# A change to a kernel

A Trainium2 kernel in Tile. Each change is traced through the code before it is run; then its result is given, and at the end why.

## The inputs

From the reference program:

~~~python
D_MODEL = 1024
BATCH = 1
SEQ = 1024
DEPTH = 2
GRID_W = 64
CTX_LEN = 256
N_EVEN = (DEPTH + 1) // 2
N_ODD = DEPTH // 2
EPS = 1e-6
CHUNK = 64
HA = 8
DKA = 64
DVA = 64
WA = HA * DVA
HB = 8
PB = 64
D_INNER = HB * PB
N_GROUPS = 2
D_STATE = 128
CONV_W = 5
XBC_DIM = D_INNER + 2 * N_GROUPS * D_STATE
REC_SPLITS = (HA * DKA, HA * DKA, HA * DKA, WA, WA, D_INNER, D_INNER, N_GROUPS * D_STATE, N_GROUPS * D_STATE, HB, HB)
IN_COLS = 3 * HA * DKA + 2 * WA + 2 * D_INNER + 2 * N_GROUPS * D_STATE + 2 * HB
H_C = 8
NOPE = 128
ROPE = 64
VH = 128
Q_LORA = 384
KV_LORA = 256
ROPE_THETA = 10000.0
Q_BLOCK = 128
ATTN_SCALE = 1.0 / math.sqrt(NOPE + ROPE)
N_EXPERTS = 16
EXPERT_FF = 1024
CAP_FACTOR = 2
kernel_name = 'hybrid_hgrn2_ssd_mla_ecmoe_diffusion'
~~~

The reference program's inputs, by name, type and shape:

~~~text
x: float32 [1, 1024, 1024]
c: float32 [1, 1024]
ctx: float32 [1, 256, 1024]
c_ctx: float32 [1024]
w_mod: float32 [2, 1024, 6144]
b_mod: float32 [2, 6144]
norm_mix: float32 [2, 1024]
norm_ffn: float32 [2, 1024]
norm_out: float32 [1024]
w_in: float32 [1, 1024, 4112]
w_out_rec: float32 [1, 1024, 1024]
conv_w: float32 [1, 5, 1024]
conv_b: float32 [1, 1024]
lb_gamma: float32 [2, 2, 512]
dt_bias: float32 [1, 2, 8]
a_log: float32 [1, 2, 8]
d_skip: float32 [1, 8]
hgrn_norm: float32 [1, 512]
mamba_norm: float32 [1, 512]
w_dq: float32 [1, 1024, 384]
q_norm: float32 [1, 384]
w_uq: float32 [1, 384, 1536]
w_dkv: float32 [1, 1024, 256]
kv_norm: float32 [1, 256]
w_ukv: float32 [1, 256, 2048]
w_kr: float32 [1, 1024, 64]
w_o: float32 [1, 1024, 1024]
w_router: float32 [2, 1024, 16]
w_gate: float32 [2, 16, 1024, 1024]
w_up: float32 [2, 16, 1024, 1024]
w_down: float32 [2, 16, 1024, 1024]
~~~

## The kernel

This version passes the check below. Parts that the changes do not touch are left out, as marked.

~~~python
import math
from contextlib import ExitStack
import numpy as np
import concourse.bass as bass
import concourse.tile as tile
from concourse import mybir
from concourse.masks import make_identity
F32 = mybir.dt.float32
F32R = mybir.dt.float32r
I32 = mybir.dt.int32
U32 = mybir.dt.uint32
U8 = mybir.dt.uint8
BF16 = mybir.dt.bfloat16
AF = mybir.ActivationFunctionType
OP = mybir.AluOpType
AX = mybir.AxisListType
PSUM = bass.MemoryType.PSUM
D = 1024
KT = 8
TC = 256
TL = 1024
T = TC + TL
NT = T // 128
# ... lines 24 to 29 stand in the diff
        self.scratch = scratch
    def bcast_rows(self, ap_row, n, parts=128):
        return bass.AP(tensor=ap_row.tensor, offset=ap_row.offset, ap=[[0, parts], [1, n]])
    def mm3(self, out, a, b, first, last, skip=False):
        mm = self.nc.tensor.matmul
        mm(out, a[0], b[0], start=first, stop=False, skip_group_check=skip)
        mm(out, a[0], b[1], start=False, stop=False, skip_group_check=skip)
        mm(out, a[1], b[0], start=False, stop=last, skip_group_check=skip)
# ... lines 38 to 40 left out
    def rstd(self, pool, ss, n, width):
        nc = self.nc
        v = pool.tile([128, n], F32, name="rs_v", bufs=3)
        nc.vector.tensor_scalar(v, ss, 1.0 / width, EPS, op0=OP.mult, op1=OP.add)
        r = pool.tile([128, n], F32, name="rs_r", bufs=3)
        nc.gpsimd.tensor_tensor(r, v, self.mhalf[:, :n], op=OP.pow)
        return r
    def constants(self):
        nc, io = self.nc, self.io
        c = self.c = self.ctx.enter_context(self.tc.tile_pool(name="consts", bufs=1))
        self.ident = c.tile([128, 128], F32, name="ident")
        make_identity(nc, self.ident)
        self.mhalf = c.tile([128, 32], F32, name="mhalf")
        nc.vector.memset(self.mhalf, -0.5)
# ... lines 55 to 68 left out
        nc, io = self.nc, self.io
# ... lines 70 to 90 left out
        nc, io = self.nc, self.io
# ... lines 92 to 106 left out
    def gla_constants(self, pool):
        nc, io = self.nc, self.io
# ... lines 109 to 117 left out
        self.zero = pool.tile([128, 32], F32, name="zero")
# ... lines 119 to 123 left out
        nc, io = self.nc, self.io
# ... lines 125 to 135 left out
    def mod_round(self, l, r, pool, psum, ptag, wtile=None, column=False):
        nc, io = self.nc, self.io
        ps = psum.tile([128, 512], F32, name="mod", tag=ptag)
        small = dict(tag="wraw", bufs=2) if pool is self.wp else dict(bufs=1)
        bm = pool.tile([128, 512], F32, name="bm", **small)
        b = io["b_mod"]
        nc.gpsimd.dma_start(bm, bass.AP(tensor=b.tensor, offset=b.offset + l * 6 * D + 2048 * r,
                                        ap=[[512, 4], [0, 32], [1, 512]]))
        for k in range(KT):
            w = wtile() if wtile else pool.tile([128, 2048], F32, name="wm", bufs=3)
            nc.sync.dma_start(w, io["w_mod"][l, 128 * k:128 * k + 128, 2048 * r:2048 * r + 2048])
# ... lines 147 to 158 stand in the diff
            src = p.rearrange("p (c j r) -> p j c r", c=4, r=32)
            dst = self.modT[l].rearrange("p (v i j c) -> p v i j c", v=2, i=2, c=4)
            for i in range(2):
                for v in range(2):
                    nc.vector.tensor_copy(dst[:, v, i], src[:, 2 * v:2 * v + 2, :, i])
                nc.vector.scalar_tensor_tensor(self.G[l][:, i, :], self.modT[l][:, 16 + 8 * i:24 + 8 * i], 1.0,
                                               self.gnT[:, 8 * l:8 * l + 8], op0=OP.add, op1=OP.mult)
    def a_transposed(self, l, groups, load, pool, psum, ahi, alo, ptag="tp", base=0):
        nc = self.nc
        for i, tiles in groups:
            xs = []
            n = len(tiles)
            ss = pool.tile([128, n], F32, name="ss", bufs=2)
            for j, t in enumerate(tiles):
# ... lines 173 to 175 left out
                nc.scalar.activation(junk, x, AF.Square, accum_out=ss[:, j:j + 1])
                xs.append(x)
            r = self.rstd(pool, ss, n, D)
            for j in range(n):
                nc.vector.tensor_scalar(xs[j], xs[j], r[:, j:j + 1], None, op0=OP.mult)
            for k in range(KT):
# ... lines 182 to 187 left out
                nc.vector.tensor_scalar(a[:, :w], p[:, :w], self.G[l][:, i, k:k + 1],
                                        self.modT[l][:, 8 * i + k:8 * i + k + 1], op0=OP.mult, op1=OP.add)
                self.split(ahi[:, k, o], alo[:, k, o], a[:, :w])
    def first_input(self, pool, psum, wp, wtile):
        nc = self.nc
        raw = pool.tile([128, KT, T], F32, name="xnt")
        groups = ((1, [0, 1]), (0, [2, 3, 4, 5]), (0, [6, 7, 8, 9]))
        for i, tiles in groups:
            n = len(tiles)
            o = slice(128 * tiles[0], 128 * tiles[0] + 128 * n)
            xs = []
            ss = pool.tile([128, n], F32, name="ss", bufs=2)
            for j, t in enumerate(tiles):
# ... lines 201 to 203 left out
                nc.scalar.activation(junk, x, AF.Square, accum_out=ss[:, j:j + 1])
                xs.append(x)
            r = self.rstd(pool, ss, n, D)
            for j in range(n):
                nc.vector.tensor_scalar(xs[j], xs[j], r[:, j:j + 1], None, op0=OP.mult)
            for k in range(KT):
                p = psum.tile([128, 512], F32, name="tp", tag="tp", bufs=2)
# ... lines 211 to 217 stand in the diff
                nc.vector.tensor_scalar(raw[:, k, o], raw[:, k, o], self.G[0][:, i, k:k + 1],
                                        self.modT[0][:, 8 * i + k:8 * i + k + 1], op0=OP.mult, op1=OP.add)
                self.split(self.ahi[:, k, o], self.alo[:, k, o], raw[:, k, o])
# ... lines 221 to 224 left out
    def wslot(self, wp, n, dt=F32R):
        return wp.tile([128, n], dt, name="w", tag="w", bufs=4)
    def token_major(self, kind, half, wp, psum):
        nc = self.nc
        w_in = self.io["w_in"][0].rearrange("(k p) n -> p k n", p=128)
        j = "igz".index(kind)
        col = 1536 + 512 * j + 256 * half
        hi = self.wslot(wp, KT * 256).rearrange("p (k n) -> p k n", n=256)
        lo = self.wslot(wp, KT * 256).rearrange("p (k n) -> p k n", n=256)
        for q in range(4):
            raw = wp.tile([128, 2, 256], F32, name="wraw", bufs=2)
            ks = slice(2 * q, 2 * q + 2)
            nc.sync.dma_start(raw, w_in[:, ks, col:col + 256])
            self.split(hi[:, ks, :], lo[:, ks, :], raw)
        for t in range(NT):
            ps = psum.tile([128, 512], F32, name="mm", tag="mm")
            o = slice(128 * t, 128 * t + 128)
# ... lines 242 to 247 stand in the diff
                nc.vector.tensor_mul(tm, ps[:, :256], tm)
            nc.gpsimd.dma_start(self.igz[2 * half:2 * half + 2, :, t, 128 * j:128 * j + 128]
                                .rearrange("c p n -> p c n"), tm.rearrange("p (c n) -> p c n", c=2))
    def raw_steps(self, wp, psum):
        nc = self.nc
        w = self.wslot(wp, 2 * KT * 16).rearrange("p (j k n) -> p j k n", j=2, n=16)
        raw = wp.tile([128, KT, 16], F32, name="draw", tag="wraw", bufs=2)
        nc.sync.dma_start(raw, self.io["w_in"][0].rearrange("(k p) n -> p k n", p=128)[:, :, 4096:4112])
        self.split(w[:, 0], w[:, 1], raw)
        ps = psum.tile([128, 512], F32, name="mm", tag="mm")
        for t in range(NT):
            o = slice(128 * t, 128 * t + 128)
# ... lines 260 to 265 stand in the diff
        n16 = [128, NT, 16]
        dt = self.dt
        tmp = self.slot("sp").rearrange("p (j t h) -> p j t h", t=NT, h=16)
        w = lambda name: tmp[:, ("sp_u", "sp_w", "sp_d", "sp_l", "sp_r").index(name)]
        nc.vector.tensor_add(dt, dt, self.dtb[:, None, :].to_broadcast(n16))
# ... lines 271 to 273 left out
        nc.vector.tensor_scalar(w1, u, 1.0, None, op0=OP.add)
# ... lines 275 to 280 left out
        nc.vector.scalar_tensor_tensor(l, d, 0.0, l, op0=OP.is_gt, op1=OP.mult)
        nc.vector.scalar_tensor_tensor(d, d, 0.0, u, op0=OP.is_equal, op1=OP.mult)
        nc.vector.tensor_add(l, l, d)
        nc.vector.scalar_tensor_tensor(dt, dt, 0.0, l, op0=OP.max, op1=OP.add)
# ... lines 285 to 287 left out
        nc.vector.scalar_tensor_tensor(self.la, dt, -1.0, self.alog[:, None, :].to_broadcast(n16),
                                       op0=OP.mult, op1=OP.mult)
        nc.vector.tensor_scalar(self.lndt, dt, 1e-37, None, op0=OP.max)
        nc.scalar.activation(self.lndt, self.lndt, AF.Ln)
        self.dt2 = pool.tile([128, NT, 8], F32, name="dt2")
        nc.vector.tensor_add(self.dt2, dt[:, :, 0:8], dt[:, :, 8:16])
        ps = psum.tile([128, 2, 512], F32, name="sA", tag="sA")[:, 0]
        for j, m in enumerate((self.le, self.ge, self.gt, self.lt, self.ones, self.ones)):
            nc.tensor.matmul(ps[:, 80 * j:80 * j + 80].rearrange("p (t h) -> p t h", h=8), m,
                             self.la[:, :, 8 * (j % 2):8 * (j % 2) + 8], start=True, stop=True)
        self.ex = pool.tile([128, 3, 2, NT, 8], F32, name="ex")
        nc.scalar.activation(self.ex.rearrange("p a d t h -> p (a d t h)"), ps[:, :480], AF.Exp)
        for d in range(2):
            nc.vector.tensor_mul(self.ex[:, 1, d], self.ex[:, 1, d], dt[:, :, 8 * d:8 * d + 8])
    def project_t(self, wp, psum, col, evac):
        nc = self.nc
        w_in = self.io["w_in"][0].rearrange("(k p) n -> p k n", p=128)
        w = self.wslot(wp, 2 * KT * 128).rearrange("p (j k n) -> p j k n", j=2, n=128)
        hi, lo = w[:, 0], w[:, 1]
        for q in range(2):
            raw = wp.tile([128, 4, 128], F32, name="craw", tag="wraw", bufs=2)
            ks = slice(4 * q, 4 * q + 4)
            nc.sync.dma_start(raw, w_in[:, ks, col:col + 128])
            self.split(hi[:, ks, :], lo[:, ks, :], raw)
        for o, n in GROUPS:
            ps = psum.tile([128, 512], F32, name="mm", tag="mm")
# ... lines 314 to 324 stand in the diff
            nc.vector.memset(u[:, lo_:hi_], 0.0)
# ... lines 326 to 332 stand in the diff
            s = o if o == 0 else o + 4
            nc.vector.tensor_scalar(y, u[:, s:s + n], w(0), None, op0=OP.mult)
# ... lines 335 to 348 stand in the diff
            p = psum.tile([128, 512], F32, name="tp", tag="tp")
            o = slice(128 * b, 128 * b + 128)
            for j, src in enumerate((*xt, bt)):
# ... lines 352 to 359 stand in the diff
        x_of = lambda b: xtok[b // 5][:, b % 5, :]
        hs = slice(4 * g, 4 * g + 4)
        h64 = lambda ap: ap.rearrange("p (h v) -> p h v", v=64)
        head = lambda ap: ap[:, :, None].to_broadcast([128, 4, 64])
        two = lambda: psum.tile([128, 2, 512], F32, name="sA", tag="sA")
        def gained(d, b, p):
            xw = work.tile([128, 256], F32, name="xw", bufs=2)
            nc.vector.tensor_mul(h64(xw), h64(x_of(b)), head(self.ex[:, 1, d, b, hs]))
            nc.tensor.matmul(p, btok[:, b, :], xw, start=True, stop=True)
        def update(d, b, s_in, s_out, p):
            if s_in is None:
# ... lines 371 to 374 left out
        sb_of = lambda b: sb[b // 5][:, b % 5, :]
        order = [1, 0] + list(range(9, 1, -1))
        for j0 in range(0, NT - 1, 3):
# ... lines 378 to 388 stand in the diff
            nc.tensor.matmul(pc, bt[:, o], ct[:, o], start=True, stop=True)
            cb = work.tile([128, 128], F32, name="cb", bufs=2)
            nc.vector.tensor_mul(cb, pc, self.offd)
            dg = work.tile([128, 1], F32, name="dg", bufs=2)
            jk = work.tile([128, 128], F32, name="jk", tag="L", bufs=4)
            nc.vector.scalar_tensor_tensor(jk, pc, 1.0, self.ident, op0=OP.mult, op1=OP.mult, accum_out=dg)
# ... lines 395 to 400 stand in the diff
                    nc.scalar.activation(L, lm, AF.Copy, scale=self.la[:, b, q:q + 1])
                    nc.vector.scalar_tensor_tensor(L, self.ident, self.lndt[:, b, q:q + 1], L, op0=OP.mult, op1=OP.add)
                    nc.tensor.matmul(pd[:, 128 * h:128 * h + 128], L, wm, start=(d == 0), stop=(d == 1))
# ... lines 404 to 417 stand in the diff
            for d in range(2):
                if st[d] is not None:
                    nc.tensor.matmul(p[:, 0, 256 * d:256 * d + 256], ct[:, o], st[d], start=True, stop=True)
            if b < NT - 1:
# ... lines 422 to 425 left out
            if b < NT - 1:
# ... lines 427 to 430 left out
            nc.vector.tensor_mul(h64(y), h64(x_of(b)), head(co))
            nc.vector.tensor_add(y, y, py)
            for d in range(2):
                if st[d] is not None:
# ... lines 435 to 439 left out
            else:
# ... lines 441 to 443 left out
                nc.sync.dma_start(z.rearrange("p (c n) -> p c n", n=128),
                                  self.igz[:, :, b, 256:384].rearrange("c p n -> p c n"))
                nc.vector.tensor_mul(yf[:, :256], yf[:, :256], z[:, :256])
                nc.vector.tensor_mul(yf[:, 256:], y, z[:, 256:])
                ss = work.tile([128, 1], F32, name="yss", bufs=2)
                nc.scalar.activation(z, yf, AF.Square, accum_out=ss)
# ... lines 450 to 469 stand in the diff
        res = []
        for d, k in enumerate(ks):
            lb = lambda j: self.lb[:, j, 4 * d + c:4 * d + c + 1]
            b = self.slot(f"b{d}")
            nc.scalar.activation(b, k, AF.Ln, scale=lb(1), bias=lb(0))
            nc.vector.tensor_scalar(k, k, lb(2), lb(1), op0=OP.mult, op1=OP.add)
            if d == 0:
                nc.vector.tensor_tensor_scan(b, self.reset, b, 0.0, op0=OP.mult, op1=OP.add)
                ref, last = 32, 63
            else:
                nc.vector.tensor_tensor_scan(b[:, ::-1], self.reset, b[:, ::-1], 0.0, op0=OP.mult, op1=OP.add)
                ref, last = 31, 0
            ga = work.tile([128, 3, 20], F32, name=f"ga{d}", bufs=2)
            br = work.tile([128, 20], F32, name="br", bufs=2)
            nc.vector.tensor_copy(br, b[:, ref:T:64])
            nc.vector.tensor_sub(ga[:, 0], b[:, last:T:64], br)
            nc.vector.tensor_copy(ga[:, 1], b[:, last:T:64])
            nc.vector.tensor_copy(ga[:, 2], br)
            nc.scalar.activation(ga, ga, AF.Exp)
            nc.vector.tensor_sub(c64(b), c64(b), br[:, :, None].to_broadcast([128, 20, 64]))
            for o, n in GROUPS:
                e = work.tile([128, 512], F32, name="e", bufs=2)
                nc.scalar.activation(e[:, :n], b[:, o:o + n], AF.Exp, scale=-1.0)
                nc.vector.tensor_mul(k[:, o:o + n], k[:, o:o + n], e[:, :n])
            nc.scalar.activation(b, b, AF.Exp)
# ... lines 495 to 514 stand in the diff
                ro = slice(64 * (n % 2), 64 * (n % 2) + 64)
                for h in range(2):
# ... lines 517 to 524 stand in the diff
                    s2 = work.tile([128, 64], F32, name=f"vs{d}", bufs=2)
                    nc.vector.scalar_tensor_tensor(s2, s, ga[:, 1, n:n + 1], w, op0=OP.mult, op1=OP.add)
# ... lines 527 to 539 stand in the diff
                lo_ = slice(128 * blk + 64 * (j // 2), 128 * blk + 64 * (j // 2) + 32)
                hi_ = slice(lo_.start + 32, lo_.start + 64)
                both = slice(lo_.start, hi_.stop)
# ... lines 543 to 545 left out
                    parts = ((32, 32, 0, hi_), (0, 32, 1, lo_), (96, 32, 1, hi_), (64, 32, None, lo_))
                so = slice(128 * blk + 32 * j, 128 * blk + 32 * j + 32)
                for h in range(2):
# ... lines 549 to 567 stand in the diff
                ops = []
                for half in range(2):
                    n = 2 * blk + half
# ... lines 571 to 601 stand in the diff
        return t
    def out_weights(self, pool, w):
# ... lines 604 to 610 left out
    def mod_rows(self, l, i, pool):
# ... lines 612 to 616 left out
        nc.vector.scalar_tensor_tensor(g, g, 1.0, nf, op0=OP.add, op1=OP.mult)
        return m2, g, sh
    def residual(self, l, rows, o, x_src, x_dst, h_dst, pool):
# ... lines 620 to 628 left out
        ss = pool.tile([128, 1], F32, name="rss", bufs=2)
        nc.scalar.activation(h, xm, AF.Square, accum_out=ss)
# ... lines 631 to 638 left out
        for half in range(2):
# ... lines 640 to 700 left out
    def experts(self, l, routes, hs, xs, m5s, ring, pool, psum):
        nc, io = self.nc, self.io
# ... lines 703 to 709 left out
        def prep(e):
            xg = pool.tile([128, D], F32, name="xg", bufs=2)
            gather(hs[0], routes[0][0][:, e:e + 1], xg)
            xt = [pool.tile([128, KT, 128], F32R, name=f"xt{j}", bufs=2) for j in range(2)]
# ... lines 714 to 730 left out
        def gate_up(e, half, q, x, acc, cg):
            xt, xct = x
# ... lines 733 to 817 left out
    def tail(self, l, w_out, fetch, streams):
        tc, nc, io = self.tc, self.nc, self.io
        with tc.tile_pool(name=f"m{l}c", bufs=1, reuse_waits="tile") as mc, \
                tc.tile_pool(name=f"m{l}r", bufs=1, reuse_waits="tile") as ring:
            aff = [mc.tile([NE, n], F32, name=f"aff{n}") for n in (TL, TC)[:len(streams)]]
            with tc.tile_pool(name=f"m{l}m", bufs=1, reuse_waits="tile") as pool, \
                    tc.tile_pool(name=f"m{l}p", bufs=1, space=PSUM, reuse_waits="tile") as psum:
# ... lines 825 to 847 left out
            with tc.tile_pool(name=f"m{l}x", bufs=1, reuse_waits="tile") as pool, \
                    tc.tile_pool(name=f"m{l}q", bufs=1, space=PSUM, reuse_waits="tile") as psum:
# ... lines 850 to 863 left out
        for half in range(2):
# ... lines 865 to 878 left out
    def rope(self, pool, out, x, cs, n):
# ... lines 880 to 883 left out
        for ax in range(2):
# ... lines 885 to 887 left out
            t1, t2 = t[0][:, :, ax, :], t[1][:, :, ax, :]
# ... lines 889 to 894 left out
    def split_weight(self, pool, name, src, shape, bufs=1, view=None):
        raw = pool.tile(shape, F32, name=name + "r", bufs=bufs)
        dst = raw if view is None else view(raw)
# ... lines 898 to 904 left out
        nc, io = self.nc, self.io
# ... lines 906 to 936 left out
    def latent_tile(self, lat, t, acc, gains, cs, wqr, pool, psum):
# ... lines 938 to 942 left out
        ss = pool.tile([128, 2], F32, name="lss", bufs=2)
# ... lines 944 to 980 left out
    def attention(self, lat, pool, psum):
        nc, io = self.nc, self.io
# ... lines 983 to 987 left out
        for hp in range(4):
# ... lines 989 to 998 left out
            for h in (2 * hp, 2 * hp + 1):
# ... lines 1000 to 1027 left out
                for qp in range(4):
                    pt = [pool.tile([128, NT, 256], F32R, name=f"pt{j}", bufs=2) for j in range(2)]
                    for half in range(2):
                        q = slice(256 * qp + 128 * half, 256 * qp + 128 * half + 128)
                        s = psum.tile([128, 3, 512], F32, name="s", tag="s", bufs=2)
                        for b, o, n in ((0, 0, 512), (1, 512, 512), (2, 1024, 256)):
                            ks = slice(o, o + n)
# ... lines 1035 to 1060 left out
                    o = pool.tile([128, 256], F32, name="oh", bufs=2)
                    nc.scalar.activation(o, p[:, :256], AF.Copy)
                    nc.gpsimd.dma_start(self.od[h, :, 256 * qp:256 * qp + 256], o)
    def layer1(self):
        tc = self.tc
        with tc.tile_pool(name="l1c", bufs=1, reuse_waits="tile") as pc:
# ... lines 1067 to 1070 left out
            with tc.tile_pool(name="l1a", bufs=1, reuse_waits="tile") as pool, \
                    tc.tile_pool(name="l1p", bufs=1, space=PSUM, reuse_waits="tile") as psum:
                self.latents(lat, pool, psum)
            with tc.tile_pool(name="l1h", bufs=1, reuse_waits="tile") as pool, \
                    tc.tile_pool(name="l1s", bufs=1, space=PSUM, reuse_waits="tile") as psum:
                self.attention(lat, pool, psum)
    def final_norm(self):
        nc = self.nc
        with self.tc.tile_pool(name="fin", bufs=1, reuse_waits="tile") as pool:
            g = self.row_const(pool, "no", self.io["norm_out"])
            for t in range(8):
# ... lines 1082 to 1085 left out
                ss = pool.tile([128, 1], F32, name="fss", bufs=4)
# ... lines 1087 to 1110 left out
    def _layer0(self, stop):
        tc, nc = self.tc, self.nc
        self.igz = self.scratch("igz", [4, 128, NT, 384])
        self.y0 = self.scratch("y0", [T, 256])
        self.ocat = self.scratch("ocat", [T, D])
        with tc.tile_pool(name="l0a", bufs=1) as pa, \
                tc.tile_pool(name="l0ps", bufs=1, space=PSUM) as psum:
            class PS:
                def tile(_, shape, dt, name=None, tag=None, bufs=2):
                    return psum.tile(shape, dt, name=name, tag=tag, bufs=2)
            ps = PS()
            self.ahi = pa.tile([128, KT, T], F32R, name="ahi")
            self.alo = pa.tile([128, KT, T], F32R, name="alo")
            self.dt = pa.tile([128, NT, 16], F32, name="dt")
# ... lines 1125 to 1182 stand in the diff
    ang = np.stack([pos // 64, pos % 64], 1).astype(np.float32)[:, :, None] * inv
    return np.concatenate([np.cos(ang).reshape(TL, 32), np.sin(ang).reshape(TL, 32)], 1).astype(np.float32)
_INS = ["x", "c", "ctx", "c_ctx", "w_mod", "b_mod", "norm_mix", "norm_ffn", "norm_out", "w_in", "w_out_rec",
        "conv_w", "conv_b", "lb_gamma", "dt_bias", "a_log", "d_skip", "hgrn_norm", "mamba_norm", "w_dq", "q_norm",
        "w_uq", "w_dkv", "kv_norm", "w_ukv", "w_kr", "w_o", "w_router", "w_gate", "w_up", "w_down"]
def kernel(**inputs):
    import concourse.bacc as _bacc
    from concourse.bass_utils import run_bass_kernel_spmd as _run
    nc = _bacc.Bacc("TRN2", target_bir_lowering=False, num_devices=1)
    arrays, io = {}, {}
    for name in _INS:
        a = np.ascontiguousarray(inputs[name])
        arrays[f"in_{name}"] = a
        io[name] = nc.dram_tensor(f"in_{name}", a.shape, mybir.dt.from_np(a.dtype), kind="ExternalInput").ap()
    arrays["rope"] = rope_table()
    io["rope"] = nc.dram_tensor("rope", (TL, 64), F32, kind="ExternalInput").ap()
    out = nc.dram_tensor("out", (1, TL, D), F32, kind="ExternalOutput").ap()
    with tile.TileContext(nc) as tc:
        Kernel(tc, io, out, lambda name, shape, dt=F32: tc.dram_tile(shape, dt, name=name)).build()
    r = _run(nc, [arrays], core_ids=[0])
    return r.results[0]["out"]
~~~

## The check

Each version is built for the chip and then run in the instruction-level simulator with its race detector on. The run must end, and the outputs must be finite and agree with the reference within bounds. A version can fail by a data race, a semaphore race, a deadlock, NaN or inf, wrong values, a read of memory that it has not written, or a refusal by the build. The simulator fills memory that was never written with NaN and refuses most reads of bytes that still belong to an earlier tile. Tile gives a tile its slot at its first write; tiles of one tag take their slots in the order in which the code first writes them, while other ready work may be reordered; a deadlock over slots is found when the kernel is built.

## Change 1, to the kernel above

~~~diff
--- before.py
+++ after.py
@@ -24,6 +24,30 @@
 EPS = 1e-6
 NE = 16
 GROUPS = ((0, 256), (256, 512), (768, 512))
+class Beside:
+    def __init__(self):
+        self.queue, self.ended = [], set()
+    def add(self, name, gen):
+        self.queue.append((name, gen))
+    def step(self):
+        name, gen = self.queue[0]
+        for us in gen:
+            return us
+        self.queue.pop(0)
+        self.ended.add(name)
+        return 0.0
+    def run(self, us):
+        while us > 0 and self.queue:
+            us -= self.step()
+    def until(self, name):
+        while name not in self.ended:
+            self.step()
+    def drain(self):
+        while self.queue:
+            self.step()
+    def cover(self, chain):
+        for us in chain:
+            self.run(us)
 class Kernel:
     def __init__(self, tc, io, out, scratch):
         self.tc, self.nc, self.io, self.out = tc, tc.nc, io, out
@@ -147,12 +171,14 @@
             for j in range(4):
                 nc.tensor.matmul(ps[32 * j:32 * j + 32, :], self.sT[:, k, :], w[:, 512 * j:512 * j + 512],
                                  start=(k == 0), stop=(k == KT - 1), skip_group_check=True)
+            yield 1.0
         mv = pool.tile([128, 512], F32, name="mv", **small)
         nc.vector.tensor_add(mv, ps, bm)
         for i in range(2):
             dst = self.mods[l, i, 2048 * r:2048 * r + 2048].rearrange("(j f) -> j f", f=512)
             nc.gpsimd.dma_start(dst, mv[i::32, :])
         if column:
+            yield 1.0
             p = psum.tile([128, 512], F32, name="tp", tag="tp", bufs=2)
             for c in range(4):
                 nc.tensor.transpose(p[:, 128 * c:128 * c + 128], mv[:, 128 * c:128 * c + 128], self.ident)
@@ -211,7 +237,8 @@
                 for j in range(n):
                     nc.tensor.transpose(p[:, 128 * j:128 * j + 128], xs[j][:, 128 * k:128 * k + 128], self.ident)
                 nc.scalar.activation(raw[:, k, o], p[:, :128 * n], AF.Copy)
-        self.mod_round(0, 0, pool, psum, "mm", wtile, column=True)
+        for _ in self.mod_round(0, 0, pool, psum, "mm", wtile, column=True):
+            pass
         for i, tiles in groups:
             o = slice(128 * tiles[0], 128 * tiles[0] + 128 * len(tiles))
             for k in range(KT):
@@ -242,6 +269,7 @@
             for k in range(KT):
                 self.mm3(ps[:, :256], (self.ahi[:, k, o], self.alo[:, k, o]), (hi[:, k, :], lo[:, k, :]),
                          k == 0, k == KT - 1)
+                yield 0.33
             tm = wp.tile([128, 256], F32, name="tm", bufs=2)
             nc.scalar.activation(tm, ps[:, :256], AF.Copy if kind == "i" else AF.Sigmoid)
             if kind == "z":
@@ -260,6 +288,7 @@
             for k in range(KT):
                 self.mm3(ps[:, 16 * t:16 * t + 16], (self.ahi[:, k, o], self.alo[:, k, o]),
                          (w[:, 0, k, :], w[:, 1, k, :]), k == 0, k == KT - 1)
+            yield 0.7
         nc.vector.tensor_copy(self.dt.rearrange("p t n -> p (t n)"), ps[:, :16 * NT])
     def step_sizes(self, pool, work, psum):
         nc = self.nc
@@ -314,11 +343,12 @@
             for k in range(KT):
                 self.mm3(ps[:, :n], (hi[:, k, :], lo[:, k, :]),
                          (self.ahi[:, k, o:o + n], self.alo[:, k, o:o + n]), k == 0, k == KT - 1)
+                yield n / 790.0
             evac(o, n, ps[:, :n])
     def slot(self, name, n=T):
         t = self.slots.tile([128, T + 8], F32, name=name, tag="slot", bufs=self.nslots)
         return t[:, :n]
-    def conv_col(self, wp, psum, ct):
+    def conv_col(self, wp, psum, ct, out):
         nc = self.nc
         u = self.slot(f"c{ct}", T + 8)
         for lo_, hi_ in ((0, 2), (258, 262), (1286, 1288)):
@@ -326,7 +356,7 @@
         def evac(o, n, p):
             s = 2 + o if o == 0 else 6 + o
             nc.scalar.activation(u[:, s:s + n], p, AF.Copy)
-        self.project_t(wp, psum, 3072 + 128 * ct, evac)
+        yield from self.project_t(wp, psum, 3072 + 128 * ct, evac)
         w = lambda j: self.colp[:, 8 * j + ct:8 * j + ct + 1]
         for o, n in GROUPS:
             y = self.cwork.tile([128, 512], F32, name="cy", bufs=1)[:, :n]
@@ -335,14 +365,10 @@
             for j in range(1, 5):
                 nc.vector.scalar_tensor_tensor(y, u[:, s + j:s + j + n], w(j), y, op0=OP.mult, op1=OP.add)
             nc.scalar.activation(u[:, o:o + n], y, AF.Silu, bias=self.colp[:, 40 + ct:41 + ct])
-        return u[:, :T]
-    def ssd_columns(self, g, wp, psum):
-        ct = self.conv_col(wp, psum, 6 + g)
-        bt = self.conv_col(wp, psum, 4 + g)
-        return ct, bt, [self.conv_col(wp, psum, 2 * g + j) for j in range(2)]
-    def ssd_turn(self, cols, psum):
-        nc = self.nc
-        ct, bt, xt = cols
+        out[ct] = u[:, :T]
+    def ssd_turn(self, g, cols, out, psum):
+        nc = self.nc
+        ct, bt, xt = cols[6 + g], cols[4 + g], (cols[2 * g], cols[2 * g + 1])
         btok = self.slot("btok").rearrange("p (t n) -> p t n", n=128)
         xtok = [self.slot(f"xtok{j}").rearrange("p (t n) -> p t n", n=256) for j in range(2)]
         for b in range(NT):
@@ -352,8 +378,9 @@
                 nc.tensor.transpose(p[:, 128 * j:128 * j + 128], src[:, o], self.ident)
             nc.scalar.activation(xtok[b // 5][:, b % 5, :], p[:, :256], AF.Copy)
             nc.scalar.activation(btok[:, b, :], p[:, 256:384], AF.Copy)
+            yield 1.0
         sb = [self.slot(f"sb{j}").rearrange("p (t n) -> p t n", n=256) for j in range(2)]
-        return ct, bt, btok, xtok, sb
+        out.extend((ct, bt, btok, xtok, sb))
     def ssd_scan(self, g, cols, work, psum):
         nc = self.nc
         ct, bt, btok, xtok, sb = cols
@@ -378,11 +405,13 @@
             part = [(j, order[j]) for j in range(j0, j0 + 3)]
             p = two()
             ps = (p[:, 0, 0:256], p[:, 0, 256:512], p[:, 1, 0:256])
+            yield 1.0
             for (j, b), q in zip(part, ps):
                 gained(1, b, q)
             for (j, b), q in zip(part, ps):
                 update(1, b, sb_of(b) if j else None, sb_of(order[j + 1]), q)
-        def kernel_of(b):
+            yield 1.0
+        def kernel_of(b, res):
             o = slice(128 * b, 128 * b + 128)
             p = two()
             pd, pc = p[:, 0], p[:, 1, 0:128]
@@ -395,6 +424,8 @@
             co = work.tile([128, 4], F32, name="co", bufs=2)
             nc.vector.scalar_tensor_tensor(co, self.dt2[:, b, hs], dg, self.dsk[:, hs], op0=OP.mult, op1=OP.add)
             for h in range(4):
+                if h % 2 == 0:
+                    yield 1.2
                 for d, (lm, wm) in enumerate(((self.gt, self.le), (self.lt, self.ge))):
                     q = 8 * d + 4 * g + h
                     L = work.tile([128, 128], F32, name="L", bufs=4)
@@ -404,14 +435,16 @@
             m = work.tile([128, 4, 128], F32, name="m", bufs=2)
             nc.scalar.activation(m, pd.rearrange("p (h t) -> p h t", t=128), AF.Exp)
             nc.vector.tensor_mul(m, m, cb[:, None, :].to_broadcast([128, 4, 128]))
-            return m, co
+            res[b] = m, co
         s = None
-        nxt = kernel_of(0)
+        ker = {}
+        yield from kernel_of(0, ker)
         for b in range(NT):
             o = slice(128 * b, 128 * b + 128)
-            m, co = nxt
             if b + 1 < NT:
-                nxt = kernel_of(b + 1)
+                yield from kernel_of(b + 1, ker)
+            yield 1.0
+            m, co = ker.pop(b)
             p = two()
             py, pu = p[:, 1, 0:256], p[:, 1, 256:512]
             st = (s, sb_of(b) if b != 1 else None)
@@ -450,20 +483,20 @@
                 r = self.rstd(work, ss, 1, 512)
                 nc.vector.scalar_tensor_tensor(yf, yf, r, self.mbn, op0=OP.mult, op1=OP.mult)
                 nc.gpsimd.dma_start(self.ocat[o, 512:1024], yf)
-    def gla_columns(self, c, wp, psum):
+    def gla_columns(self, c, wp, psum, work, out):
         nc = self.nc
         q = self.slot("q")
         def evac_q(o, n, p):
             nc.scalar.activation(q[:, o:o + n], p, AF.Sigmoid)
             nc.vector.tensor_mul(q[:, o:o + n], p, q[:, o:o + n])
-        self.project_t(wp, psum, 128 * c, evac_q)
+        yield from self.project_t(wp, psum, 128 * c, evac_q)
         ks = []
         for d in range(2):
             k = self.slot(f"k{d}")
-            self.project_t(wp, psum, 512 * (d + 1) + 128 * c,
-                           lambda o, n, p, k=k: nc.scalar.activation(k[:, o:o + n], p, AF.Sigmoid))
+            yield from self.project_t(wp, psum, 512 * (d + 1) + 128 * c,
+                                      lambda o, n, p, k=k: nc.scalar.activation(k[:, o:o + n], p, AF.Sigmoid))
             ks.append(k)
-        return q, ks
+        out[c] = q, ks
     def gla_gates(self, c, q, ks, work):
         nc = self.nc
         c64 = lambda ap: ap.rearrange("p (n t) -> p n t", t=64)
@@ -495,20 +528,26 @@
             nc.vector.tensor_mul(b, b, q)
             res.append((k, b, ga))
         return res
-    def gla_states(self, d, k, ga, v, work, psum):
-        nc = self.nc
-        ts = self.slot(f"ts{d}").rearrange("p (n t) -> p n t", t=64)
-        order = list(range(20)) if d == 0 else [3, 2, 1, 0] + list(range(19, 3, -1))
-        s = None
-        for j0 in range(0, 20, 8):
-            part = order[j0:min(j0 + 8, 19)]
-            blocks = sorted({n // 2 for n in order[j0:j0 + 8]})
+    def gla_chain(self, c, gates, work, psum):
+        nc = self.nc
+        v = work.tile([128, NT, 128], F32, name="v", bufs=2)
+        nc.sync.dma_start(v, self.igz[c, :, :, 0:128])
+        hgn = work.tile([128, 128], F32, name="hgn", bufs=1)
+        nc.gpsimd.dma_start(hgn, self.bcast_rows(self.io["hgrn_norm"][:, 128 * c:128 * c + 128], 128))
+        ts = [self.slot(f"ts{d}").rearrange("p (n t) -> p n t", t=64) for d in range(2)]
+        order = [list(range(20)), [3, 2, 1, 0] + list(range(19, 3, -1))]
+        state = [None, None]
+        def states(j0, d):
+            k, _, ga = gates[d]
+            part = order[d][j0:min(j0 + 8, 19)]
+            blocks = sorted({n // 2 for n in order[d][j0:j0 + 8]})
+            m = len(blocks)
             pt = psum.tile([128, 512], F32, name="tp", tag="tp")
             for j, blk in enumerate(blocks):
                 nc.tensor.transpose(pt[:, 128 * j:128 * j + 128], k[:, 128 * blk:128 * blk + 128], self.ident)
             kt = work.tile([128, 4, 128], F32, name="kt", bufs=2)
-            m = len(blocks)
             nc.scalar.activation(kt[:, :m, :], pt[:, :128 * m].rearrange("p (t n) -> p t n", n=128), AF.Copy)
+            yield self.cov[0]
             p = psum.tile([128, 2, 512], F32, name="sA", tag="sA")
             at = lambda n: p[:, n % 2, 64 * blocks.index(n // 2):64 * blocks.index(n // 2) + 64]
             for n in part:
@@ -517,8 +556,9 @@
                     ch = slice(64 * h, 64 * h + 64)
                     nc.tensor.matmul(at(n)[ch], kt[ro, blocks.index(n // 2), ch], v[ro, n // 2, ch],
                                      start=True, stop=True)
+            s = state[d]
             for j, n in enumerate(part):
-                nxt = order[j0 + j + 1]
+                nxt = order[d][j0 + j + 1]
                 w = work.tile([128, 64], F32, name="vw", bufs=3)
                 nc.scalar.activation(w, at(n), AF.Copy, scale=ga[:, 0, n:n + 1])
                 if s is not None:
@@ -527,13 +567,9 @@
                     s = s2
                 else:
                     s = w
-                nc.vector.tensor_scalar(ts[:, nxt, :], s, ga[:, 2, nxt:nxt + 1], None, op0=OP.mult)
-        return ts
-    def gla_scan(self, c, res, v, work, psum):
-        nc = self.nc
-        hgn = work.tile([128, 128], F32, name="hgn", bufs=1)
-        nc.gpsimd.dma_start(hgn, self.bcast_rows(self.io["hgrn_norm"][:, 128 * c:128 * c + 128], 128))
-        oh = work.tile([128, NT, 2, 64], F32, name="oh", bufs=1)
+                nc.vector.tensor_scalar(ts[d][:, nxt, :], s, ga[:, 2, nxt:nxt + 1], None, op0=OP.mult)
+            state[d] = s
+            yield self.cov[1]
         def scores(blk):
             p = psum.tile([128, 2, 512], F32, name="sA", tag="sA")
             for j in range(4):
@@ -549,19 +585,44 @@
                     ch = slice(64 * h, 64 * h + 64)
                     for col, n, d, to in parts:
                         nc.tensor.matmul(p[32 * j:32 * j + 32, h, col:col + n],
-                                         self.zero[ch, :] if d is None else res[d][0][ch, so],
-                                         res[d or 0][1][ch, to], start=True, stop=True, skip_group_check=True)
+                                         self.zero[ch, :] if d is None else gates[d][0][ch, so],
+                                         gates[d or 0][1][ch, to], start=True, stop=True, skip_group_check=True)
             am = [work.tile([128, 2, 2, 64], F32, name=f"am{d}", bufs=2 - d) for d in range(2)]
             for d in range(2):
                 nc.vector.tensor_mul(am[d], p[:, :, None, 64 * d:64 * d + 64].to_broadcast([128, 2, 2, 64]),
                                      self.amask[d])
             nc.vector.tensor_add(am[0], am[0], am[1])
             return p, am[0].rearrange("p h c t -> p h (c t)")
+        yield self.cov[2]
+        for j0 in range(0, 20, 8):
+            for d in range(2):
+                yield from states(j0, d)
+        oh = v.rearrange("p t (h v) -> p t h v", v=64)
+        ss = work.tile([128, NT, 2], F32, name="oss", bufs=1)
+        r = work.tile([128, NT, 2], F32, name="ors", bufs=1)
+        dst = self.ocat[:, 128 * c:128 * c + 128].rearrange("(t p) n -> p t n", p=128)
+        def finish(t0, n):
+            t = slice(t0, t0 + n)
+            e = lambda: work.tile([128, 512], F32, name="fe", tag="e", bufs=2)[:, :128 * n]
+            sq = e().rearrange("p (t h v) -> p t h v", h=2, v=64)
+            nc.scalar.activation(sq, oh[:, t], AF.Square)
+            nc.vector.tensor_reduce(ss[:, t], sq, AX.X, OP.add)
+            nc.vector.tensor_scalar(ss[:, t], ss[:, t], 1.0 / 64, EPS, op0=OP.mult, op1=OP.add)
+            nc.gpsimd.tensor_tensor(r[:, t], ss[:, t], self.mhalf[:, :2 * n].rearrange("p (t h) -> p t h", h=2),
+                                    op=OP.pow)
+            g = e().rearrange("p (t n) -> p t n", n=128)
+            nc.sync.dma_start(g, self.igz[c, :, t, 128:256])
+            nc.vector.tensor_mul(g, g, hgn[:, None, :].to_broadcast([128, n, 128]))
+            nc.vector.tensor_mul(oh[:, t], oh[:, t], r[:, t, :, None].to_broadcast([128, n, 2, 64]))
+            nc.vector.tensor_mul(oh[:, t], oh[:, t], g.rearrange("p t (h v) -> p t h v", h=2))
+            nc.gpsimd.dma_start(dst[:, t], oh[:, t].rearrange("p t h v -> p t (h v)"))
         nxt = scores(0)
+        yield self.cov[3]
         for blk in range(NT):
             p, a = nxt
             if blk + 1 < NT:
                 nxt = scores(blk + 1)
+            yield self.cov[4]
             po = p[:, :, 128:192]
             for h in range(2):
                 ch = slice(64 * h, 64 * h + 64)
@@ -571,31 +632,15 @@
                     for d, first in ((0, 0), (1, 3)):
                         if n != first:
                             ops.append((po[64 * half:64 * half + 64, h, :],
-                                        res[d][1][ch, 64 * n:64 * n + 64], res[d][2][ch, n, :]))
+                                        gates[d][1][ch, 64 * n:64 * n + 64], ts[d][ch, n, :]))
                 nc.tensor.matmul(po[:, h, :], a[:, h, :], v[:, blk, ch], start=True, stop=not ops,
                                  skip_group_check=True)
-                for j, (out, l, r) in enumerate(ops):
-                    nc.tensor.matmul(out, l, r, start=False, stop=(j == len(ops) - 1), skip_group_check=True)
+                for j, (out, l, r_) in enumerate(ops):
+                    nc.tensor.matmul(out, l, r_, start=False, stop=(j == len(ops) - 1), skip_group_check=True)
             nc.scalar.activation(oh[:, blk], po, AF.Copy)
-        ss = work.tile([128, NT, 2], F32, name="oss", bufs=1)
-        for t0 in range(0, NT, 4):
-            n = min(4, NT - t0)
-            sq = work.tile([128, 512], F32, name="sq", tag="e", bufs=2)
-            sq = sq.rearrange("p (t h v) -> p t h v", h=2, v=64)[:, :n]
-            nc.scalar.activation(sq, oh[:, t0:t0 + n], AF.Square)
-            nc.vector.tensor_reduce(ss[:, t0:t0 + n], sq, AX.X, OP.add)
-        r = self.rstd(work, ss.rearrange("p t h -> p (t h)"), 20, 64)
-        r = r.rearrange("p (t h) -> p t h", h=2)
-        dst = self.ocat[:, 128 * c:128 * c + 128].rearrange("(t p) n -> p t n", p=128)
-        for t0 in range(0, NT, 4):
-            n = min(4, NT - t0)
-            ts = slice(t0, t0 + n)
-            g = work.tile([128, 512], F32, name="g", tag="e", bufs=2).rearrange("p (t n) -> p t n", n=128)[:, :n]
-            nc.sync.dma_start(g, self.igz[c, :, ts, 128:256])
-            nc.vector.tensor_mul(g, g, hgn[:, None, :].to_broadcast([128, n, 128]))
-            nc.vector.tensor_mul(oh[:, ts], oh[:, ts], r[:, ts, :, None].to_broadcast([128, n, 2, 64]))
-            nc.vector.tensor_mul(oh[:, ts], oh[:, ts], g.rearrange("p t (h v) -> p t h v", h=2))
-            nc.gpsimd.dma_start(dst[:, ts], oh[:, ts].rearrange("p t h v -> p t (h v)"))
+            yield self.cov[5]
+            if blk in (3, 7, 9):
+                finish(blk // 4 * 4, blk % 4 + 1)
     def row_const(self, pool, name, src, bufs=1, parts=128):
         t = pool.tile([parts, D], F32, name=name, bufs=bufs)
         self.nc.sync.dma_start(t, self.bcast_rows(src, D, parts))
@@ -1125,58 +1170,65 @@
             with tc.tile_pool(name="l0w", bufs=1) as wp:
                 self.wp = wp
                 wtile = lambda: self.wslot(wp, 2048, F32)
-                with tc.tile_pool(name="l0b", bufs=1) as pb:
+                with tc.tile_pool(name="l0b", bufs=1, reuse_waits="tile") as pb:
                     self.mod_inputs(pb, ps)
                     self.first_input(pb, ps, wp, wtile)
                 with tc.tile_pool(name="l0c", bufs=1, reuse_waits="tile") as pc, \
-                        tc.tile_pool(name="l0s", bufs=1, reuse_waits="tile") as self.slots:
+                        tc.tile_pool(name="l0s", bufs=1, reuse_waits="tile") as self.slots, \
+                        tc.manual_schedule(engines={mybir.EngineType.PE}):
                     self.nslots = 11
-                    tm = lambda kind, half: self.token_major(kind, half, wp, ps)
+                    self.cov = (1.0, 2.5, 2.0, 1.6, 1.6, 1.2)
+                    side = Beside()
+                    tm = lambda kind, half: side.add(f"{kind}{half}", self.token_major(kind, half, wp, ps))
+                    rnd = lambda l, r: side.add(f"m{l}{r}", self.mod_round(l, r, wp, ps, "mm", wtile,
+                                                                          column=(l == 1 and r == 0)))
                     self.layer0_constants(pc, ps)
-                    def beside(filler, chain):
-                        p0 = tc.tile_snap_priority()
-                        f = filler()
-                        with tc.high_priority(offset=tc.tile_snap_priority() - p0):
-                            chain()
-                        return f
                     with tc.tile_pool(name="l0ssd", bufs=1, reuse_waits="tile") as work:
                         self.cwork = work
                         self.ssd_constants(work)
-                        self.raw_steps(wp, ps)
-                        c0 = self.ssd_columns(0, wp, ps)
+                        cols = {}
+                        side.add("dt", self.raw_steps(wp, ps))
+                        for ct in (0, 1, 4, 6):
+                            side.add(f"c{ct}", self.conv_col(wp, ps, ct, cols))
+                        side.until("c6")
                         self.step_sizes(work, work, ps)
-                        t0 = self.ssd_turn(c0, ps)
-                        def next_group():
-                            c = self.ssd_columns(1, wp, ps)
-                            tm("z", 0)
-                            tm("z", 1)
-                            return c
-                        c1 = beside(next_group, lambda: self.ssd_scan(0, t0, work, ps))
-                        t1 = self.ssd_turn(c1, ps)
-                        def first_pair():
-                            c = self.gla_columns(0, wp, ps)
-                            tm("i", 0)
-                            return c
-                        cols = beside(first_pair, lambda: self.ssd_scan(1, t1, work, ps))
+                        for ct in (7, 5, 2, 3):
+                            side.add(f"c{ct}", self.conv_col(wp, ps, ct, cols))
+                        tm("z", 0)
+                        tm("z", 1)
+                        turned = []
+                        side.run(4.0)
+                        side.cover(self.ssd_turn(0, cols, turned, ps))
+                        side.cover(self.ssd_scan(0, turned, work, ps))
+                        side.until("c3")
+                        tm("i", 0)
+                        gcols = {}
+                        turned = []
+                        side.run(4.0)
+                        side.cover(self.ssd_turn(1, cols, turned, ps))
+                        side.until("z1")
+                        side.add("g0", self.gla_columns(0, wp, ps, work, gcols))
+                        side.cover(self.ssd_scan(1, turned, work, ps))
+                        side.until("g0")
+                        side.until("i0")
                     with tc.tile_pool(name="l0gla", bufs=1, reuse_waits="tile") as work:
                         self.gla_constants(work)
+                        gates = {0: self.gla_gates(0, *gcols[0], work)}
+                        def columns(c):
+                            yield from self.gla_columns(c, wp, ps, work, gcols)
+                            gates[c] = self.gla_gates(c, *gcols[c], work)
                         rounds = (((0, 1),), ((0, 2),), ((1, 0),), ((1, 1), (1, 2)))
                         for c in range(4):
-                            gates = self.gla_gates(c, *cols, work)
-                            v = work.tile([128, NT, 128], F32, name="v", bufs=1)
-                            nc.sync.dma_start(v, self.igz[c, :, :, 0:128])
-                            def filler():
-                                cols = self.gla_columns(c + 1, wp, ps) if c < 3 else None
-                                if c < 3:
-                                    tm("gig"[c], (0, 1, 1)[c])
-                                for l, r in rounds[c]:
-                                    self.mod_round(l, r, wp, ps, "mm", wtile, column=(l == 1 and r == 0))
-                                return cols
-                            def chain():
-                                res = [(k, b, self.gla_states(d, k, ga, v, work, ps))
-                                       for d, (k, b, ga) in enumerate(gates)]
-                                self.gla_scan(c, res, v, work, ps)
-                            cols = beside(filler, chain)
+                            if c < 3:
+                                side.add(f"g{c + 1}", columns(c + 1))
+                                tm("gig"[c], (0, 1, 1)[c])
+                            for lr in rounds[c]:
+                                rnd(*lr)
+                            side.cover(self.gla_chain(c, gates.pop(c), work, ps))
+                            if c < 3:
+                                side.until(f"g{c + 1}")
+                                side.until("gig"[c] + str((0, 1, 1)[c]))
+                        side.drain()
 def rope_table():
     pos = np.arange(TL)
     inv = (np.float32(10000.0) ** (-np.arange(16, dtype=np.float32) / np.float32(16))).astype(np.float32)
~~~

### Trace

**Step 1. The diff in order.**
- `Beside`: a queue of named generators. `step` runs the head, `until(name)` steps until the name is in `ended`, `cover` runs side work at each yield of a chain.
- `mod_round`, `token_major`, `raw_steps`, `project_t`: yields added. PSUM tag "mm", SBUF tags "w" and "wraw".
- `first_input`: exhausts `mod_round`.
- `conv_col`, `ssd_turn`, `ssd_scan`: generators with results in `out`/`res`. Tags "slot", "tp", "sA", "m", "co".
- `gla_columns`: a generator that fills `out[c]`.
- `gla_chain`: replaces `gla_states` and `gla_scan`. The two directions interleave, `oh` becomes a view of `v` (bufs 2), and `finish` runs after blocks 3, 7 and 9.
- `_layer0`: TensorE order set by hand (`manual_schedule`), driver rewritten with `side.add`, `until`, `cover`.

**Step 2. PSUM tags under interleaving.** With TensorE in code order, a tag is safe if its live tiles never exceed its buffers in code order. "mm" has 2. Only side generators take it during a cover, one runs at a time, and each evacuates before its next tile, so one is live. "tp" has 2: `ssd_turn`, `states` and the column part of `mod_round` each copy it out before yielding. "sA" has 2: `kernel_of` holds one to its end and the loop then takes another. In `gla_chain`, block `blk` and `scores(blk + 1)` make two, and the copy to `oh[:, blk]` ends the first before `scores(blk + 2)`. Banks: 2 + 2 + 2·2 = 8. This closes.

**Step 3. Can a foreign `start=True` land inside an accumulation?** `kernel_of` yields between head pairs, when `stop=(d == 1)` has closed the earlier head. Side matmuls go to "mm" or "tp" tiles, which are other banks. `project_t` stays open across yields in its own bank, which no chain touches. The Trainium skill's PSUM page limits the clearing of written-bits to one bank and the quadrants written, so these sums survive.

**Step 4. The 11 slots.** SSD group 0: c0, c1, c4, c6 (4), c7 and c5 beside the turn (2), btok and xtok (3) make 9. After the turn c0 and c1 are dead: 7 + sb (2) + c2, c3 (2) = 11. Group 1: four columns and btok, xtok make 7; then c2 and c3 die, sb adds 2 and g0 adds 3, giving 10. GLA: k0, k1, b0, b1, ts0, ts1 (6) plus the next q, k0, k1, b0, b1 (5) = 11. It fits exactly.

**Step 5. Other tags.** "ga0" and "ga1" have 2 each: the current and the next pair. A "vw" tile serves as `s` only until the second trip of the first `states` call; afterwards `state[d]` holds a "vs{d}" tile, one name per direction. "m" and "co": block b and b+1, 2 of 2. "wraw": `bm` and `mv`, 2 of 2. "e": `sq` and `g`, 2. "am0": 2. None overflows.

**Step 6. `oh` over `v`.** `nc.scalar.activation(oh[:, blk], po, AF.Copy)` overwrites `v[:, blk]`. All `states` reads come before `scores(0)`, and both heads' matmuls with `v[:, blk, ch]` precede the copy in code. Later blocks read other columns. The order is a tracked write after read. The layout [128, 2, 64] agrees.

**Step 7. z and i in `igz`.** Scan 1 reads columns 256:384, and `side.until("z1")` stands before it. `v` of chains 0 and 1 reads i half 0, behind `until("i0")`. Chains 2 and 3 need i half 1, which is queued at c = 1 and flushed by `until("i1")`. The name "i1" is unique. These are written first.

**Step 8. g in `igz`.** `finish` does `nc.sync.dma_start(g, self.igz[c, :, t, 128:256])`. Who writes that for c = 0? Only `token_major("g", 0)`, from `tm("gig"[c], ...)` at c = 0. It is queued behind `columns(1)`, and the queue is empty before that. No `until` stands ahead of `side.cover(self.gla_chain(0, ...))`, so only the covered time decides.

**Step 9. Running chain 0 by hand.** `columns(1)` is three projections, each with 8 steps of 256/790 = 0.324 (a) and 16 steps of 512/790 = 0.648 (b), about 38.9 in all. `run` overshoots by up to one step per call.
- `cov[2]` = 2.0: 7a.
- states 1: 1.0 gives 1a + 2b; 2.5 gives 4b, so 6b. states 2: 8b, 12b. states 3: 14b, then 2b finish projection 1 and 4a begin projection 2.
- states 4: 8a, then 4b. states 5: 6b, 10b. states 6: 12b, 16b, so projection 2 is done.
- `cov[3]` = 1.6: 5a of projection 3.
- block 0: 1.6 gives 3a + 1b; 1.2 gives 2b, so 3b. block 1: 6b, 8b. block 2: 11b, 13b. block 3: 1.6 gives 16b.
- block 3's `cov[5]` = 1.2: `columns(1)` resumes, emits its gates and ends (0.0); then `token_major("g", 0)` takes 4 steps of 0.33.

Now `blk in (3, 7, 9)` calls `finish(0, 4)`. Token tile t = 0 has only k = 0..3 of 8 accumulated, and its `tm` has not been stored. The read of `igz[0, :, 0:4, 128:256]` is therefore emitted with no earlier write to those bytes.

**Step 10. Can anything repair the order?** Tracking by access history makes the later store wait for this read, not the reverse. No other code writes columns 128:256: i goes to 0:128, z to 256:384, by `128 * j`. So the load brings in unwritten DRAM on every schedule, which the simulator has filled with NaN.

`tensor_mul(g, g, hgn...)` and `oh[:, t] * g` would carry it into `ocat[:, 0:128]`, and thus towards the outputs, if the load itself were let through.

**Step 11. Later trips.** Blocks 4 to 7 give 4·2.8 = 11.2 more, overshoot included about 36 steps; `finish(4, 4)` needs tiles 4 to 7, of which tile 4 alone already needs 41 steps, so it also reads unwritten bytes.

At the end of c = 0, `until("g0")` returns at once, since the earlier `side.add("g0", self.gla_columns(...))` already put "g0" into `ended`. Chain 1 is little harmed, because the rest of that token work heads its queue. Chain 2 needs g half 1, queued behind `columns(3)` in the same trip, so it meets the same gap; its later `until("g1")` is void too.

**Step 12. `finish` operands.** `mhalf[:, :2 * n]` takes 8 of 32 columns, and GpSimd works in SBUF only. Legal.

**Step 13. Weighing.** Slots, banks and tile order hold, so the build should go through, and Tile orders the later store, so no race is expected. The certain fault is the gate load in `finish(0, 4)` ahead of its producer. Its cause is a read of unwritten DRAM; since those bytes hold NaN, the forecast is that the run shows it as NaN on the way to the output, with an unwritten-read report as the nearest alternative.

Verdict before the run: it produces NaN or inf (chance of passing: 4 in 100).

### Result

The version produced NaN or inf.

~~~text
NonfiniteError: igz_82 has 65536 nan elements, 100%
~~~

## Trying a fix

Steps 8, 9 and 11 found it: 65536 is 128 * 4 * 128, the gate load of `finish(0, 4)`; igz_82 is `igz`, all NaN. The repair finishes g half 0 before chain 0 and half 1 before chain 2, under names the columns no longer share.

~~~diff
--- before.py
+++ after.py
@@ -1203,4 +1203,5 @@
                         side.until("c3")
                         tm("i", 0)
+                        tm("g", 0)
                         gcols = {}
                         turned = []
@@ -1208,6 +1209,7 @@
                         side.cover(self.ssd_turn(1, cols, turned, ps))
                         side.until("z1")
-                        side.add("g0", self.gla_columns(0, wp, ps, work, gcols))
+                        side.add("gla0", self.gla_columns(0, wp, ps, work, gcols))
                         side.cover(self.ssd_scan(1, turned, work, ps))
+                        side.until("gla0")
                         side.until("g0")
                         side.until("i0")
@@ -1221,12 +1223,14 @@
                         for c in range(4):
                             if c < 3:
-                                side.add(f"g{c + 1}", columns(c + 1))
-                                tm("gig"[c], (0, 1, 1)[c])
+                                side.add(f"gla{c + 1}", columns(c + 1))
+                            if c < 2:
+                                tm("ig"[c], 1)
                             for lr in rounds[c]:
                                 rnd(*lr)
                             side.cover(self.gla_chain(c, gates.pop(c), work, ps))
                             if c < 3:
-                                side.until(f"g{c + 1}")
-                                side.until("gig"[c] + str((0, 1, 1)[c]))
+                                side.until(f"gla{c + 1}")
+                            if c < 2:
+                                side.until("ig"[c] + "1")
                         side.drain()
 def rope_table():
~~~

All stores of g half 0 are now emitted before chain 0, and those of i half 1 and g half 1 before chain 2, so each gate load follows its producer. Token work takes no "slot" tile, so the count of 11 stands, and side jobs still run one at a time. The remaining risk is a second fault hidden behind the NaN, such as a race or a space limit resting on left-out lines; a pass is likelier. Chance of passing: 77 in 100.

The patched version passed the check.

The run confirms that the NaN came from gate loads emitted before their stores; the patched version was not run on a chip. The patch cures this: both g halves are stored in code before their chains. It leaves no token work beside chain 2: g half 0 moves to SSD group 1, i half 1 to chain 0 and g half 1 to chain 1. The words "all NaN" above hold only for the 65536 elements that were read: `igz` has 4 * 128 * 10 * 384 elements, and its z columns and i half 0 had been stored. `side.until("g0")` adds nothing, since that job heads the queue before "gla0". No hunk was tested alone.

## Why change 1 failed

The rule comes from the code and the message: a load takes what earlier code stored. Before the change `f = filler()` emitted the g stores ahead of the code of `chain()`, and the raised priority did not alter that order. A chip would be harmed: Tile gives the load no wait for a store that stands later in the code, so the gate would be stale DRAM content (not run).

The trace in hindsight. The forecast was right. Steps 8 and 9 decided it, and a recount of the covered time agrees with the hand run. Step 11 also holds: 36 further steps make 40, and storing tile 4 needs a 41st resumption. The result settles the doubt between NaN and an unwritten-read report. Chain 2's gap with g half 1 and the void `until("g1")`, named in step 11, are absent from the patched version, which finishes that half during trip c = 1 and gives the columns names of their own.

To carry over. When producers become queued generators drained by time estimates, find for every scratch load what makes its stores come before it in code, such as an `until` on that job or on one queued after it, and check that the name in an `until` was not already ended by another generator.
